# A change to a kernel

A Trainium2 kernel in Tile for eight cores. Each change is traced through the code before it is run; then its result is given, and at the end why.

## The inputs

From the reference program:

~~~python
D_MODEL = 1024
BATCH = 1
SEQ = 256
DEPTH = 1
MLA_HEADS = 8
MLA_NOPE = 64
MLA_ROPE = 32
MLA_V = 64
Q_LORA = 256
KV_LORA = 128
ROPE_THETA = 10000.0
ATTN_Q_BLOCK = 128
MOBA_HEADS = 8
MOBA_HD = 64
MOBA_BLOCK = 256
MOBA_TOPK = 3
MOBA_Q_CHUNK = 16
D_FF = 2816
CONV_W = 3
MIX_W = MLA_HEADS * MLA_V + MOBA_HEADS * MOBA_HD
MOBA_W = MOBA_HEADS * MOBA_HD
IN_COLS = Q_LORA + KV_LORA + MLA_ROPE + 3 * MOBA_W
SPLITS = [Q_LORA, Q_LORA + KV_LORA, Q_LORA + KV_LORA + MLA_ROPE,
          Q_LORA + KV_LORA + MLA_ROPE + MOBA_W, Q_LORA + KV_LORA + MLA_ROPE + 2 * MOBA_W]
EPS = 1e-5
kernel_name = "hymba_mla_moba_deepnorm_convffn"
_first_inputs = setup_float32
_narrow_inputs = setup_float32
~~~

The reference program's inputs, by name, type and shape, before any split over the cores:

~~~text
x: bfloat16 [1, 256, 1024]
w_in: bfloat16 [1, 1024, 1952]
q_norm_g: bfloat16 [1, 256]
w_uq: bfloat16 [1, 256, 768]
kv_norm_g: bfloat16 [1, 128]
w_ukv: bfloat16 [1, 128, 1024]
w_o: bfloat16 [1, 1024, 1024]
ln1_g: bfloat16 [1, 1024]
ln1_b: bfloat16 [1, 1024]
w_up: bfloat16 [1, 1024, 5632]
conv_w: bfloat16 [1, 3, 5632]
conv_b: bfloat16 [1, 5632]
w_down: bfloat16 [1, 2816, 1024]
ln2_g: bfloat16 [1, 1024]
ln2_b: bfloat16 [1, 1024]
~~~

## The kernel

This version passes the check below.

~~~python
import numpy as np
import ml_dtypes
import concourse.bass as bass
import concourse.tile as tile
from concourse import mybir
BF = mybir.dt.bfloat16
F32 = mybir.dt.float32
F32R = mybir.dt.float32r
ALU = mybir.AluOpType
ACTF = mybir.ActivationFunctionType
AX = mybir.AxisListType
ET = mybir.EngineType
NPBF = ml_dtypes.bfloat16
NEG = -1e30
ALPHA = float(2.0 ** 0.25)
EPS = 1e-5
def input_shard_spec():
    ax = ("core_a", "core_b", "hbm")
    return {
        "w_uq": (None, None, ax),
        "w_ukv": (None, None, ax),
        "w_down": (None, ax, None),
    }
def _tables():
    half = 16
    inv = (10000.0 ** (-np.arange(half, dtype=np.float32) / half)).astype(np.float32)
    ang = np.arange(256, dtype=np.float32)[:, None] * inv[None, :]
    cos, sin = np.cos(ang).T, np.sin(ang).T
    rope = np.concatenate([cos, cos, -sin, sin] * 2, 0).astype(np.float32)
    p = np.arange(128)
    q = np.arange(128)[:, None]
    k = np.arange(128)[None, :]
    tab = np.zeros((8, 128, 640), np.float32)
    for h in range(8):
        slope = 2.0 ** (-(h + 1))
        tab[h, :, 128:256] = np.where(k <= q, 0.0, NEG)
        tab[h, :, 256:384] = -slope * (128 + q - k)
        tab[h, :, 384:512] = np.where(k <= q, -slope * (q - k), NEG)
        for t in range(32):
            row = 32 * h + t
            tab[h, row % 128, 512 + 32 * (row // 128) + t] = 1.0
        for b in range(2):
            tab[h, p, 576 + 32 * b + 16 * b + p % 16] = 1.0
    return rope, tab.astype(NPBF)
def kernel(tc, ins, outs):
    nc = tc.nc
    rope_np, tab_np = _tables()
    d_rope = nc.inline_tensor(rope_np, name="c_rope")
    d_tab = nc.inline_tensor(tab_np, name="c_tab")
    x, w_in, w_o = ins["x"], ins["w_in"], ins["w_o"]
    w_up, w_dn = ins["w_up"], ins["w_down"]
    out = outs[0]
    groups = [list(range(8))]
    with (
        tc.sbuf_pool(name="sb", bufs=1) as sb,
        tc.psum_pool(name="psp", bufs=1) as psp,
        nc.allow_non_contiguous_dma(reason="small parameter vectors"),
        tc.manual_schedule(engines={ET.PE, ET.Activation, ET.DVE, ET.Pool, ET.SP}),
    ):
        def ps(bank, shape, dt=F32):
            return psp.tile(shape, dt, tag=f"bank{bank}", name=f"bank{bank}")
        def st(shape, dt, name):
            return sb.tile(shape, dt, name=name)
        mm = nc.tensor.matmul
        x_sb = st([128, 2, 1024], BF, "x_sb")
        wc = st([128, 8, 416], BF, "wc")
        wqkv = st([128, 8, 192], BF, "wqkv")
        wuq_r = st([128, 2, 96], BF, "wuq_r")
        wukv = st([128, 128], BF, "wukv")
        qg = st([128, 2], BF, "qg")
        kvg = st([128, 1], BF, "kvg")
        rope = st([128, 256], F32, "rope")
        tab = st([128, 640], BF, "tab")
        wo = st([128, 8, 1024], BF, "wo")
        gb = st([128, 4, 256], BF, "gb")
        crow = st([8, 352], BF, "crow")
        wup = st([128, 8, 704], BF, "wup")
        wdn = st([128, 3, 1024], BF, "wdn")
        xr = x[0].rearrange("(h p) d -> p h d", p=128)
        wir = w_in[0].rearrange("(k p) c -> p k c", p=128)
        wur = w_up[0].rearrange("(k p) c -> p k c", p=128)
        for hk in range(2):
            nc.sync.dma_start(x_sb[:, :, 512 * hk:512 * hk + 512], xr[:, :, 512 * hk:512 * hk + 512])
            nc.sync.dma_start(wc[:, 4 * hk:4 * hk + 4, :], wir[:, 4 * hk:4 * hk + 4, 0:416])
        pid = nc.sync.partition_id()
        nc.sync.dma_start(wukv[:], ins["w_ukv"][0])
        nc.sync.dma_start(wuq_r[:], ins["w_uq"][0].rearrange("(k p) c -> p k c", p=128))
        nc.sync.dma_start(kvg[:], ins["kv_norm_g"][0].rearrange("(k p) -> p k", p=128))
        nc.sync.dma_start(qg[:], ins["q_norm_g"][0].rearrange("(k p) -> p k", p=128))
        nc.sync.dma_start(rope[:], d_rope[:, :])
        for i in range(3):
            nc.sync.dma_start(wqkv[:, :, 64 * i:64 * i + 64], wir[:, :, bass.ds(416 + 512 * i + pid * 64, 64)])
        nc.sync.dma_start(tab[:], d_tab[bass.ds(pid, 1)].rearrange("o p c -> p (o c)"))
        nc.sync.dma_start(
            crow[0:6, :],
            ins["conv_w"][0].rearrange("q (i c) -> q i c", i=2)[:, :, bass.ds(pid * 352, 352)])
        nc.sync.dma_start(
            crow[6:8, :], ins["conv_b"][0].rearrange("(i c) -> i c", i=2)[:, bass.ds(pid * 352, 352)])
        for hh in range(2):
            nc.sync.dma_start(
                wo[64 * hh:64 * hh + 64, :, :],
                w_o[0, 512 * hh:512 * hh + 512, :].rearrange("(r p) c -> p r c", p=64),
            )
        for i, n in enumerate(("ln1_g", "ln1_b")):
            nc.sync.dma_start(gb[:, i, :], ins[n][0].rearrange("(j o c) -> j o c", j=4, o=1).to_broadcast([4, 32, 256]))
        dm = st([128, 256], BF, "dm")
        nc.vector.memset(dm[:], 0.0)
        nhalf = st([128, 2], F32, "nhalf")
        nc.vector.memset(nhalf[:], -0.5)
        warm = st([128, 1], F32, "warm")
        nc.scalar.activation(warm[:], nhalf[:, 0:1], ACTF.Exp)
        okv = st([128, 2], BF, "okv")
        nc.vector.memset(okv[:, 0:1], 1.0 / 128)
        nc.vector.memset(okv[:, 1:2], 96.0 / 256)
        idf = st([128, 128], F32, "idf")
        nc.gpsimd.memset(idf[:], 1.0)
        nc.gpsimd.affine_select(
            out=idf[:], in_=idf[:], compare_op=ALU.is_equal, fill=0.0, base=0, pattern=[[-1, 128]], channel_multiplier=1)
        ident = st([128, 128], BF, "ident")
        nc.vector.tensor_copy(ident[:], idf[:])
        idr = st([128, 128], F32R, "idr")
        nc.vector.tensor_copy(idr[:], idf[:])
        e32 = st([128, 32], F32, "e32")
        nc.vector.tensor_reduce(e32[:], idf[:].rearrange("p (j t) -> p t j", t=32), AX.X, ALU.add)
        m32 = st([128, 4, 32], F32R, "m32")
        nc.vector.tensor_copy(m32[:], e32[:].rearrange("p (o t) -> p o t", o=1).to_broadcast([128, 4, 32]))
        m32f = m32[:].rearrange("p j t -> p (j t)")
        mask4 = st([128, 4], F32, "mask4")
        nc.vector.tensor_reduce(mask4[:], idf[:].rearrange("p (j t) -> p j t", t=32), AX.X, ALU.add)
        epsr = st([1, 24], F32R, "epsr")
        nc.vector.memset(epsr[:].bitcast(F32), 0.0)
        nc.vector.memset(epsr[:, 2:3].bitcast(F32), 1024 * EPS / ALPHA ** 2)
        one1 = st([1, 128], F32R, "one1")
        nc.vector.memset(one1[:].bitcast(F32), 1.0)
        hg = st([128, 258], BF, "hg")
        nc.vector.memset(hg[:, 0:2], 0.0)
        taps = st([128, 3, 8], F32, "taps")
        nc.vector.memset(taps[:], 0.0)
        def dummies(bank, n):
            d = ps(bank, [128, 256])
            for _ in range(n):
                mm(d[:], dm[:, 0:128], dm[:], start=True, stop=True)
        a2a = st([128, 8, 32], BF, "a2a")
        x1g = [st([128, 8, 4, 32], BF, f"x1g{c}") for c in range(2)]
        rs = {(b, n): st([128, 512], BF, f"rs{b}{n}") for b in range(2) for n in range(2)}
        fin = [st([64, 8, 256], BF, f"fin{i}") for i in range(2)]
        with tc.collective(
            replica_groups=groups,
            shared_outs=[a2a[:], x1g[0][:], x1g[1][:], fin[0][:], fin[1][:]] + [t[:] for t in rs.values()],
            sems=9,
        ) as cc:
            dummies(7, 13)
            xT = st([128, 8, 256], BF, "xT")
            wkr = st([128, 8, 64], BF, "wkr")
            p_kv = ps(0, [128, 256])
            p_cq = [ps(1 + i, [128, 256]) for i in range(2)]
            p_kr = ps(3, [128, 256])
            def x_t(g):
                for kk in range(2):
                    tp = ps(4 + 2 * g + kk, [128, 2, 256], BF)
                    k = 4 * g + 2 * kk
                    for k2 in range(2):
                        for h in range(2):
                            nc.tensor.transpose(
                                tp[:, k2, 128 * h:128 * h + 128], x_sb[:, h, 128 * (k + k2):128 * (k + k2) + 128], ident[:])
                    if kk == 0:
                        nc.vector.tensor_copy(xT[:, k:k + 2, :], tp[:])
                    else:
                        nc.scalar.copy(xT[:, k:k + 2, :], tp[:])
            def kr_w(g):
                s4 = slice(4 * g, 4 * g + 4)
                nc.gpsimd.tensor_copy(wkr[:, s4, 0:32], wc[:, s4, 384:416])
                nc.gpsimd.tensor_copy(wkr[:, s4, 32:48], wc[:, s4, 400:416])
                nc.gpsimd.tensor_copy(wkr[:, s4, 48:64], wc[:, s4, 384:400])
            def part(g, dst, lhs, **kw):
                for k in range(4 * g, 4 * g + 4):
                    mm(dst, lhs(k), xT[:, k, :], start=k == 0, stop=k == 7, **kw)
            l_kv = lambda k: wc[:, k, 256:384]
            l_q0 = lambda k: wc[:, k, 0:128]
            l_q1 = lambda k: wc[:, k, 128:256]
            l_kr = lambda k: wkr[:, k, :]
            wuk = st([128, 64], F32R, "wuk")
            wuq = st([128, 2, 128], F32R, "wuq")
            x_t(0)
            kr_w(0)
            part(0, p_kv[:], l_kv)
            part(0, p_cq[0][:], l_q0)
            x_t(1)
            kr_w(1)
            nc.vector.tensor_copy(wuk[:], wukv[:, 0:64])
            qgf = st([128, 2], F32, "qgf")
            nc.gpsimd.tensor_copy(qgf[:], qg[:])
            nc.gpsimd.tensor_copy(wuq[:, :, 0:96], wuq_r[:])
            nc.gpsimd.tensor_copy(wuq[:, :, 96:112], wuq_r[:, :, 80:96])
            nc.gpsimd.tensor_copy(wuq[:, :, 112:128], wuq_r[:, :, 64:80])
            def part_kr(g):
                for k in range(4 * g, 4 * g + 4):
                    o = 64 * (k % 2)
                    mm(p_kr[o:o + 64, :], wkr[:, k, :], xT[:, k, :], start=k < 2, stop=k > 5, tile_position=(0, o))
            part(0, p_cq[1][:], l_q1)
            part(1, p_kv[:], l_kv)
            part_kr(0)
            for k in (4, 5):
                mm(p_cq[0][:], l_q0(k), xT[:, k, :], start=False, stop=False)
            sq_kv = st([128, 256], BF, "sq_kv")
            nc.scalar.activation(sq_kv[:], p_kv[:], ACTF.Square)
            p_ms = ps(4, [128, 4])
            for h in range(2):
                mm(p_ms[:, h:h + 1], sq_kv[:, 128 * h:128 * h + 128], okv[:, 0:1], start=True, stop=True)
            for k in (6, 7):
                mm(p_cq[0][:], l_q0(k), xT[:, k, :], start=False, stop=k == 7)
            part(1, p_cq[1][:], l_q1)
            part_kr(1)
            ckv = st([128, 256], F32R, "ckv")
            nc.vector.tensor_scalar(ckv[:], p_kv[:], kvg[:], None, ALU.mult)
            tms = st([128, 4], F32, "tms")
            nc.vector.tensor_scalar(tms[:, 0:2], p_ms[:, 0:2], EPS, None, ALU.add)
            rk = st([128, 2], F32R, "rk")
            nc.gpsimd.tensor_tensor(rk[:], tms[:, 0:2], nhalf[:], ALU.pow)
            ckvb = st([128, 256], BF, "ckvb")
            nc.gpsimd.tensor_copy(ckvb[:], ckv[:].bitcast(F32))
            cq = st([128, 2, 256], F32R, "cq")
            sq_q = st([128, 2, 256], BF, "sq_q")
            nc.scalar.activation(cq[:, 0, :], p_cq[0][:], ACTF.Copy, scale=qgf[:, 0:1])
            nc.scalar.activation(sq_q[:, 0, :], p_cq[0][:], ACTF.Square)
            p_k = ps(5, [128, 256])
            mm(p_k[0:64, :], wuk[:], ckv[:], start=True, stop=True)
            nc.vector.tensor_scalar(cq[:, 1, :], p_cq[1][:], qg[:, 1:2], None, ALU.mult)
            kraw = st([64, 256], F32, "kraw")
            nc.scalar.copy(kraw[:], p_k[0:64, :])
            nc.scalar.activation(sq_q[:, 1, :], p_cq[1][:], ACTF.Square)
            ukr = st([128, 256], F32R, "ukr")
            nc.vector.tensor_tensor(ukr[:], p_kr[:], rope[:], ALU.mult)
            p_rk = ps(7, [128, 256])
            for h in range(2):
                mm(p_rk[0:64, 128 * h:128 * h + 128], rk[:, h:h + 1].to_broadcast([128, 64]), idr[:], start=True, stop=True)
            p_q = ps(6, [128, 256])
            for i in range(2):
                mm(p_q[:], wuq[:, i, :], cq[:, i, :], start=i == 0, stop=i == 1)
            p_k2 = ps(3, [128, 256])
            mm(p_k2[64:128, :], m32f[:, 64:128], ukr[:], start=True, stop=True, tile_position=(0, 64))
            for h in range(2):
                for i in range(2):
                    mm(p_ms[:, 2 + h:3 + h], sq_q[:, i, 128 * h:128 * h + 128], okv[:, 1:2], start=i == 0, stop=i == 1)
            kT1 = st([128, 256], F32R, "kT1")
            qT1 = st([128, 256], F32R, "qT1")
            nc.vector.tensor_tensor(kT1[0:64, :], kraw[:], p_rk[0:64, :], ALU.mult)
            nc.scalar.copy(qT1[0:64, :], p_q[0:64, :])
            nc.vector.tensor_scalar(tms[:, 2:4], p_ms[:, 2:4], 96.0 * EPS, None, ALU.add)
            rq = st([128, 2], F32, "rq")
            nc.gpsimd.tensor_tensor(rq[:], tms[:, 2:4], nhalf[:], ALU.pow)
            nc.scalar.copy(kT1[64:128, :], p_k2[64:128, :])
            nc.vector.tensor_tensor(qT1[64:128, :], p_q[64:128, :], rope[64:128, :], ALU.mult)
            p_qk = ps(0, [128, 256])
            for k in range(4):
                mm(p_qk[:], wqkv[:, k, 0:128], xT[:, k, :], start=k == 0, stop=False)
            units = [(0, 1), (0, 0), (1, 1), (1, 0)]
            S = {}
            def score(u, qT, kT):
                h, t = u
                nk = 128 * (t + 1)
                s = S[u] = ps({(0, 1): 1, (0, 0): 2, (1, 1): 6, (1, 0): 7}[u], [128, nk])
                a0 = 256 * h + 256 - nk
                mm(s[:], ident[:], tab[:, a0:a0 + nk], start=True, stop=False, skip_group_check=True)
                mm(s[:], qT[:, 128 * t:128 * t + 128], kT[:, 0:nk], start=False, stop=True, skip_group_check=True)
            score(units[0], qT1, kT1)
            score(units[1], qT1, kT1)
            for k in range(4, 8):
                mm(p_qk[:], wqkv[:, k, 0:128], xT[:, k, :], start=False, stop=k == 7)
            qT2 = st([64, 256], BF, "qT2")
            kT2 = st([64, 256], BF, "kT2")
            p_v = ps(5, [128, 4, 64])
            for h in range(2):
                for k in range(8):
                    mm(p_v[:, h, :], xT[:, k, 128 * h:128 * h + 128], wqkv[:, k, 128:192], start=k == 0, stop=k == 7)
            for h in range(2):
                mm(p_v[:, 2 + h, :], ckvb[:, 128 * h:128 * h + 128], wukv[:, 64:128], start=True, stop=True)
            nm, pr, rsum = {}, {}, {}
            def maxes(u):
                h, t = u
                nm[u] = st([128, 1], F32, f"nm{h}{t}")
                nc.vector.tensor_reduce(nm[u][:], S[u][:], AX.X, ALU.max, negate=True)
                if h == 0:
                    nc.vector.tensor_scalar(nm[u][:], nm[u][:], rq[:, t:t + 1], None, ALU.mult)
            def expo(u):
                h, t = u
                pr[u] = st([128, 128 * (t + 1)], BF, f"pr{h}{t}")
                rsum[u] = st([128, 1], F32, f"rsum{h}{t}")
                nc.scalar.activation(
                    pr[u][:], S[u][:], ACTF.Exp, bias=nm[u][:], scale=1.0 if h else rq[:, t:t + 1], accum_out=rsum[u][:])
            def recip(u):
                nc.vector.reciprocal(rsum[u][:], rsum[u][:])
            def norm(u):
                nc.vector.tensor_scalar(pr[u][:], pr[u][:], rsum[u][:], 1.0 / ALPHA, ALU.mult, ALU.mult)
            v_sb = st([128, 4, 64], BF, "v_sb")
            pT, tps = {}, {}
            p_o = {}
            oT = st([128, 256], BF, "oT")
            def trans(u):
                h, t = u
                tps[u] = ps({(0, 1): 0, (0, 0): 3, (1, 1): 1, (1, 0): 2}[u], [128, t + 1, 128], BF)
                for kt in range(t + 1):
                    nc.tensor.transpose(tps[u][:, kt, :], pr[u][:, 128 * kt:128 * kt + 128], ident[:])
            def evac(u, cp):
                h, t = u
                pT[u] = st([128, t + 1, 128], BF, f"pT{h}{t}")
                cp(pT[u][:], tps[u][:])
            def pv(u):
                h, t = u
                p_o[u] = ps({(0, 1): 4, (0, 0): 5, (1, 1): 6, (1, 0): 7}[u], [128, 128])
                for kt in range(t + 1):
                    v = v_sb[:, 2 + kt, :] if h == 0 else v_sb[:, kt, :]
                    mm(p_o[u][64 * h:64 * h + 64, :], v, pT[u][:, kt, :], start=kt == 0, stop=kt == t)
            def oev(u, cp):
                h, t = u
                cp(oT[64 * h:64 * h + 64, 128 * t:128 * t + 128], p_o[u][64 * h:64 * h + 64, :])
            u0, u1, u2, u3 = units
            maxes(u0)
            expo(u0)
            nc.vector.tensor_copy(kT2[:], p_qk[64:128, :])
            nc.scalar.activation(qT2[:], p_qk[0:64, :], ACTF.Copy, scale=0.125)
            score(u2, qT2, kT2)
            score(u3, qT2, kT2)
            maxes(u1)
            expo(u1)
            for h in range(2):
                nc.vector.tensor_scalar(v_sb[:, 2 + h, :], p_v[:, 2 + h, :], rk[:, h:h + 1].bitcast(F32), None, ALU.mult)
            recip(u0)
            maxes(u2)
            expo(u2)
            norm(u0)
            trans(u0)
            maxes(u3)
            expo(u3)
            recip(u1)
            norm(u1)
            dummies(4, 3)
            trans(u1)
            recip(u2)
            norm(u2)
            recip(u3)
            norm(u3)
            evac(u0, nc.scalar.copy)
            nc.scalar.copy(v_sb[:, 0:2, :], p_v[:, 0:2, :])
            evac(u1, nc.scalar.copy)
            trans(u2)
            evac(u2, nc.vector.tensor_copy)
            pv(u0)
            trans(u3)
            evac(u3, nc.scalar.copy)
            oev(u0, nc.vector.tensor_copy)
            pv(u1)
            pv(u2)
            oev(u1, nc.scalar.copy)
            pv(u3)
            oev(u2, nc.vector.tensor_copy)
            oev(u3, nc.scalar.copy)
            nc.scalar.activation(warm[:], rsum[u3][:], ACTF.Silu)
            nc.vector.tensor_copy(wup[0:1, 0, 351:353], oT[64:65, 0:2])
            nc.sync.dma_start(wup[:, :, 352:704], wur[:, :, bass.ds(2816 + pid * 352, 352)])
            nc.sync.dma_start(wup[:, :, 0:352], wur[:, :, bass.ds(pid * 352, 352)])
            inc = cc.remote_dma_broadcast_einops(
                a2a[:], oT[:].rearrange("p (s t) -> p s t", s=8), remote_sem=cc.sems[0], rearrange="R p S t -> S p R t")
            cc.wait_inc(cc.sems[0], inc, acquire=[a2a[:]])
            tq = ps(0, [128, 3, 8], BF)
            for m in range(3):
                w = 128 if m < 2 else 96
                nc.tensor.transpose(tq[0:w, m, :], crow[:, 128 * m:128 * m + w], ident[0:8, 0:8])
            p_mix = ps(1, [128, 256])
            for j in range(4):
                for h in range(2):
                    mm(p_mix[32 * j:32 * j + 32, :], tab[:, 512 + 32 * h:544 + 32 * h], x_sb[:, h, 256 * j:256 * j + 256],
                       start=h == 0, stop=False, tile_position=(0, 32 * j), skip_group_check=True)
            p_st1 = ps(2, [128, 24])
            mm(p_st1[:], one1[:], epsr[:], start=True, stop=False, skip_group_check=True)
            dummies(3, 1)
            nc.vector.tensor_copy(taps[:, 0:2, :], tq[:, 0:2, :])
            nc.vector.tensor_copy(taps[0:96, 2, :], tq[0:96, 2, :])
            upt = st([128, 3, 4], F32, "upt")
            nc.vector.tensor_scalar(
                upt[:], taps[:].rearrange("p m (q i) -> p m q i", i=2)[:, :, :, 1], 1.0 / ALPHA, None, ALU.mult)
            diag = st([128, 3, 128], BF, "diag")
            for q in range(3):
                nc.vector.tensor_scalar(diag[:, q, :], ident[:], taps[:, 2, 2 * q:2 * q + 1], None, ALU.mult)
            def layer_norm(p_in, p_st, gi, dst, nm_, done, dum=None):
                bst = st([128, 6], F32, "bst" + nm_)
                nc.vector.bn_stats(bst[:], p_in)
                bsx = st([128, 4, 6], F32R, "bsx" + nm_)
                nc.vector.tensor_tensor(
                    bsx[:], bst[:].rearrange("p (o s) -> p o s", o=1).to_broadcast([128, 4, 6]),
                    mask4[:].rearrange("p (j o) -> p j o", o=1).to_broadcast([128, 4, 6]), ALU.mult)
                if dum:
                    dummies(3, dum[0])
                mm(p_st[:], m32f, bsx[:].rearrange("p j s -> p (j s)"), start=False, stop=True, skip_group_check=True)
                if dum:
                    dummies(3, dum[1])
                mv = st([128, 2], F32, "mv" + nm_)
                nc.vector.bn_aggr(mv[:], p_st[:])
                rs_ = st([128, 1], F32, "rs_" + nm_)
                nc.gpsimd.tensor_tensor(rs_[:], mv[:, 1:2], nhalf[:, 0:1], ALU.pow)
                t1 = st([128, 256], F32, "t1" + nm_)
                nc.vector.scalar_tensor_tensor(t1[:], p_in, mv[:, 0:1], gb[:, gi, :], ALU.subtract, ALU.mult)
                if done is None:
                    nc.vector.scalar_tensor_tensor(dst[:], t1[:], rs_[:], gb[:, gi + 1, :], ALU.mult, ALU.add)
                    return
                for c in range(2):
                    cs = slice(128 * c, 128 * c + 128)
                    nc.vector.scalar_tensor_tensor(
                        dst[:, cs], t1[:, cs], rs_[:], gb[:, gi + 1, cs], ALU.mult, ALU.add)
                    done(c)
            for r in range(8):
                for j in range(4):
                    mm(p_mix[32 * j:32 * j + 32, :], a2a[:, r, :], wo[:, r, 256 * j:256 * j + 256],
                       start=False, stop=r == 7, tile_position=(0, 32 * j), skip_group_check=True)
            x1l = st([128, 256], BF, "x1l")
            def send_x1(c):
                tp = ps(4 + c, [128, 128], BF)
                nc.tensor.transpose(tp[:], x1l[:, 128 * c:128 * c + 128], ident[:])
                x1T = st([128, 4, 32], BF, f"x1T{c}")
                nc.scalar.copy(x1T[:].rearrange("p j t -> p (j t)"), tp[:])
                inc = cc.remote_dma_broadcast_einops(
                    x1g[c][:], x1T[:], remote_sem=cc.sems[1 + c], repeat="R p k t -> S p R k t")
                cc.wait_inc(cc.sems[1 + c], inc, acquire=[x1g[c][:]])
            layer_norm(p_mix[:], p_st1, 0, x1l, "1", send_x1, (0, 8))
            p_dn = ps(6, [128, 256])
            mm(p_dn[:], ident[:], x1l[:], start=True, stop=False, skip_group_check=True)
            p_st2 = ps(7, [128, 24])
            mm(p_st2[:], one1[:], epsr[:], start=True, stop=False, skip_group_check=True)
            dummies(3, 8)
            nc.gpsimd.tensor_copy(wdn[0:1, 0, 0:1], x1g[1][0:1, 0, 0, 0:1])
            nc.sync.dma_start(wdn[:, 0:2, :], w_dn[0, 0:256, :].rearrange("(m p) c -> p m c", p=128))
            nc.sync.dma_start(wdn[0:96, 2, :], w_dn[0, 256:352, :])
            for i, n in enumerate(("ln2_g", "ln2_b")):
                nc.sync.dma_start(gb[:, 2 + i, :], ins[n][0].rearrange("(j o c) -> j o c", j=4, o=1).to_broadcast([4, 32, 256]))
            act = st([128, 3, 256], BF, "act")
            HP = {}
            def up(m, i, c):
                w = 128 if m < 2 else 96
                if c == 0:
                    HP[m, i] = ps({(0, 1): 0, (0, 0): 1, (1, 1): 2, (1, 0): 4, (2, 1): 5, (2, 0): 3}[m, i], [128, 256])
                c0 = 352 * i + 128 * m
                for j in range(4):
                    mm(HP[m, i][0:w, :], wup[:, 2 * j + c, c0:c0 + w], x1g[c][:, :, j, :],
                       start=c == 0 and j == 0, stop=c == 1 and j == 3)
            def conv(m, i):
                w = 128 if m < 2 else 96
                y = st([128, 256], BF, f"y{m}{i}")
                hp = HP[m, i]
                tap = lambda q: upt[0:w, m, q:q + 1] if i else taps[0:w, m, 2 * q:2 * q + 1]
                nc.scalar.activation(y[0:w, :], hp[0:w, :], ACTF.Identity, bias=tap(3), scale=tap(2))
                nc.vector.scalar_tensor_tensor(y[0:w, 1:256], hp[0:w, 0:255], tap(1), y[0:w, 1:256], ALU.mult, ALU.add)
                nc.vector.scalar_tensor_tensor(y[0:w, 2:256], hp[0:w, 0:254], tap(0), y[0:w, 2:256], ALU.mult, ALU.add)
                return y
            def silu(m, src, **kw):
                w = 128 if m < 2 else 96
                sg = st([128, 256], BF, f"sg{m}")
                nc.scalar.activation(sg[0:w, :], src[0:w, :], ACTF.Silu, **kw)
                return sg
            def gate_conv_pe():
                pc = ps(0, [128, 256])
                for q in range(3):
                    mm(pc[0:96, :], diag[0:96, q, 0:96], hg[0:96, q:q + 256], start=q == 0, stop=q == 2)
                return silu(2, pc, bias=taps[0:96, 2, 6:7])
            def gate_mul(m, y, sg):
                w = 128 if m < 2 else 96
                nc.vector.tensor_tensor(
                    act[0:w, m, :].rearrange("p (b s a) -> p s b a", b=2, s=8),
                    sg[0:w, :].rearrange("p (s b a) -> p s b a", b=2, s=8),
                    y[0:w, :].rearrange("p (s b a) -> p s b a", b=2, s=8), ALU.mult)
            up(0, 1, 0)
            up(0, 0, 0)
            up(0, 1, 1)
            yu0 = conv(0, 1)
            up(0, 0, 1)
            yg0 = conv(0, 0)
            up(1, 1, 0)
            up(1, 1, 1)
            yu1 = conv(1, 1)
            sg0 = silu(0, yg0)
            gate_mul(0, yu0, sg0)
            up(1, 0, 0)
            up(1, 0, 1)
            yg1 = conv(1, 0)
            up(2, 1, 0)
            up(2, 1, 1)
            yu2 = conv(2, 1)
            sg1 = silu(1, yg1)
            gate_mul(1, yu1, sg1)
            up(2, 0, 0)
            up(2, 0, 1)
            nc.scalar.copy(hg[0:96, 2:258], HP[2, 0][0:96, :])
            part = {}
            def down(ms, b, n, dp):
                for m in ms:
                    w = 128 if m < 2 else 96
                    wd = 512 // len(dp)
                    for i, d in enumerate(dp):
                        mm(d[:], act[0:w, m, 128 * b:128 * b + 128], wdn[0:w, m, 512 * n + wd * i:512 * n + wd * i + wd],
                           start=m == 0, stop=m == 2)
            def send(b, n, dp):
                pt = st([128, 512], BF, f"part{b}{n}")
                if len(dp) == 2:
                    nc.vector.tensor_copy(pt[:, 0:256], dp[0][:])
                    nc.scalar.copy(pt[:, 256:512], dp[1][:])
                elif n == 0:
                    nc.scalar.copy(pt[:], dp[0][:])
                else:
                    nc.vector.tensor_copy(pt[:], dp[0][:])
                sem = cc.sems[3 + 2 * b + n]
                inc = cc.remote_dma_broadcast_einops(
                    rs[b, n][:], pt[:], remote_sem=sem, rearrange="R (S a) c -> S (R a) c")
                cc.wait_inc(sem, inc, acquire=[rs[b, n][:]])
            d00, d01, d10 = [ps(1, [128, 512])], [ps(2, [128, 512])], [ps(4, [128, 512])]
            d11 = [ps(3, [128, 256]), ps(5, [128, 256])]
            down([0], 0, 0, d00)
            down([0], 0, 1, d01)
            sg2 = gate_conv_pe()
            gate_mul(2, yu2, sg2)
            down([1], 0, 0, d00)
            down([1], 0, 1, d01)
            down([0, 1], 1, 0, d10)
            down([2], 0, 0, d00)
            send(0, 0, d00)
            down([2], 0, 1, d01)
            send(0, 1, d01)
            down([2], 1, 0, d10)
            send(1, 0, d10)
            down([0, 1, 2], 1, 1, d11)
            send(1, 1, d11)
            for b in range(2):
                for n in range(2):
                    for jj in range(2):
                        j = 2 * n + jj
                        mm(p_dn[32 * j:32 * j + 32, :], tab[:, 576 + 32 * b:608 + 32 * b], rs[b, n][:, 256 * jj:256 * jj + 256],
                           start=False, stop=b == 1, tile_position=(0, 32 * j), skip_group_check=True)
            yl = st([128, 256], BF, "yl")
            layer_norm(p_dn[:], p_st2, 2, yl, "2", None)
            for i in range(2):
                inc = cc.remote_dma_broadcast_einops(
                    fin[i][:], yl[64 * i:64 * i + 64, :], remote_sem=cc.sems[7 + i], repeat="R p f -> S p R f")
                cc.wait_inc(cc.sems[7 + i], inc, acquire=[fin[i][:]])
        ov = out[0].rearrange("(r t) (j c) -> j t r c", t=32, j=4)
        for j in range(4):
            (nc.sync if j % 2 == 0 else nc.scalar).dma_start(ov[j], fin[j // 2][32 * (j % 2):32 * (j % 2) + 32, :, :])
~~~

## The check

Each version is built for the chip and then run in the instruction-level simulator with its race detector on. The run must end, and the outputs must be finite and agree with the reference within bounds. A version can fail by a data race, a semaphore race, a deadlock, NaN or inf, wrong values, a read of memory that it has not written, or a refusal by the build. The simulator fills memory that was never written with NaN and refuses most reads of bytes that still belong to an earlier tile. Tile gives a tile its slot at its first write; tiles of one tag take their slots in the order in which the code first writes them, while other ready work may be reordered; a deadlock over slots is found when the kernel is built.

## Change 1, to the kernel above

~~~diff
--- before.py
+++ after.py
@@ -72,7 +72,8 @@
         rope = st([128, 256], F32, "rope")
         tab = st([128, 640], BF, "tab")
         wo = st([128, 8, 1024], BF, "wo")
-        gb = st([128, 4, 256], BF, "gb")
+        gb = st([128, 2, 256], BF, "gb")
+        gb2 = st([128, 2, 128], BF, "gb2")
         crow = st([8, 352], BF, "crow")
         wup = st([128, 8, 704], BF, "wup")
         wdn = st([128, 3, 1024], BF, "wdn")
@@ -127,7 +128,16 @@
         m32f = m32[:].rearrange("p j t -> p (j t)")
         mask4 = st([128, 4], F32, "mask4")
         nc.vector.tensor_reduce(mask4[:], idf[:].rearrange("p (j t) -> p j t", t=32), AX.X, ALU.add)
-        epsr = st([1, 24], F32R, "epsr")
+        e16 = st([128, 16], F32, "e16")
+        nc.vector.tensor_reduce(e16[:], idf[:].rearrange("p (g a) -> p a g", a=16), AX.X, ALU.add)
+        m16 = st([128, 8, 16], F32R, "m16")
+        nc.vector.tensor_copy(m16[:], e16[:].rearrange("p (o a) -> p o a", o=1).to_broadcast([128, 8, 16]))
+        mask8 = st([128, 8], F32, "mask8")
+        nc.vector.tensor_reduce(mask8[:], idf[:].rearrange("p (g a) -> p g a", a=16), AX.X, ALU.add)
+        pick = st([128, 2, 64], BF, "pick")
+        nc.gpsimd.tensor_copy(
+            pick[:].rearrange("p b (j a) -> p b j a", a=16), ident[:].rearrange("p (j b a) -> p b j a", b=2, a=16))
+        epsr = st([1, 48], F32R, "epsr")
         nc.vector.memset(epsr[:].bitcast(F32), 0.0)
         nc.vector.memset(epsr[:, 2:3].bitcast(F32), 1024 * EPS / ALPHA ** 2)
         one1 = st([1, 128], F32R, "one1")
@@ -143,11 +153,11 @@
         a2a = st([128, 8, 32], BF, "a2a")
         x1g = [st([128, 8, 4, 32], BF, f"x1g{c}") for c in range(2)]
         rs = {(b, n): st([128, 512], BF, f"rs{b}{n}") for b in range(2) for n in range(2)}
-        fin = [st([64, 8, 256], BF, f"fin{i}") for i in range(2)]
+        fin = {(b, jh): st([128, 512], BF, f"fin{b}{jh}") for b in range(2) for jh in range(2)}
         with tc.collective(
             replica_groups=groups,
-            shared_outs=[a2a[:], x1g[0][:], x1g[1][:], fin[0][:], fin[1][:]] + [t[:] for t in rs.values()],
-            sems=9,
+            shared_outs=[a2a[:], x1g[0][:], x1g[1][:]] + [t[:] for t in [*rs.values(), *fin.values()]],
+            sems=11,
         ) as cc:
             dummies(7, 13)
             xT = st([128, 8, 256], BF, "xT")
@@ -372,7 +382,7 @@
                     mm(p_mix[32 * j:32 * j + 32, :], tab[:, 512 + 32 * h:544 + 32 * h], x_sb[:, h, 256 * j:256 * j + 256],
                        start=h == 0, stop=False, tile_position=(0, 32 * j), skip_group_check=True)
             p_st1 = ps(2, [128, 24])
-            mm(p_st1[:], one1[:], epsr[:], start=True, stop=False, skip_group_check=True)
+            mm(p_st1[:], one1[:], epsr[:, 0:24], start=True, stop=False, skip_group_check=True)
             dummies(3, 1)
             nc.vector.tensor_copy(taps[:, 0:2, :], tq[:, 0:2, :])
             nc.vector.tensor_copy(taps[0:96, 2, :], tq[0:96, 2, :])
@@ -400,9 +410,6 @@
                 nc.gpsimd.tensor_tensor(rs_[:], mv[:, 1:2], nhalf[:, 0:1], ALU.pow)
                 t1 = st([128, 256], F32, "t1" + nm_)
                 nc.vector.scalar_tensor_tensor(t1[:], p_in, mv[:, 0:1], gb[:, gi, :], ALU.subtract, ALU.mult)
-                if done is None:
-                    nc.vector.scalar_tensor_tensor(dst[:], t1[:], rs_[:], gb[:, gi + 1, :], ALU.mult, ALU.add)
-                    return
                 for c in range(2):
                     cs = slice(128 * c, 128 * c + 128)
                     nc.vector.scalar_tensor_tensor(
@@ -422,16 +429,20 @@
                     x1g[c][:], x1T[:], remote_sem=cc.sems[1 + c], repeat="R p k t -> S p R k t")
                 cc.wait_inc(cc.sems[1 + c], inc, acquire=[x1g[c][:]])
             layer_norm(p_mix[:], p_st1, 0, x1l, "1", send_x1, (0, 8))
-            p_dn = ps(6, [128, 256])
-            mm(p_dn[:], ident[:], x1l[:], start=True, stop=False, skip_group_check=True)
-            p_st2 = ps(7, [128, 24])
-            mm(p_st2[:], one1[:], epsr[:], start=True, stop=False, skip_group_check=True)
+            p_dn = [ps(6 + b, [128, 128]) for b in range(2)]
+            for b in range(2):
+                for hh in range(2):
+                    mm(p_dn[b][64 * hh:64 * hh + 64, :], pick[:, b, :], x1l[:, 128 * hh:128 * hh + 128],
+                       start=True, stop=False, tile_position=(0, 64 * hh), skip_group_check=True)
             dummies(3, 8)
             nc.gpsimd.tensor_copy(wdn[0:1, 0, 0:1], x1g[1][0:1, 0, 0, 0:1])
             nc.sync.dma_start(wdn[:, 0:2, :], w_dn[0, 0:256, :].rearrange("(m p) c -> p m c", p=128))
             nc.sync.dma_start(wdn[0:96, 2, :], w_dn[0, 256:352, :])
             for i, n in enumerate(("ln2_g", "ln2_b")):
-                nc.sync.dma_start(gb[:, 2 + i, :], ins[n][0].rearrange("(j o c) -> j o c", j=4, o=1).to_broadcast([4, 32, 256]))
+                for hh in range(2):
+                    nc.sync.dma_start(
+                        gb2[64 * hh:64 * hh + 64, i, :],
+                        ins[n][0].rearrange("(j h o c) -> h j o c", j=4, h=2, o=1)[hh].to_broadcast([4, 16, 128]))
             act = st([128, 3, 256], BF, "act")
             HP = {}
             def up(m, i, c):
@@ -518,27 +529,64 @@
             gate_mul(2, yu2, sg2)
             down([1], 0, 0, d00)
             down([1], 0, 1, d01)
-            down([0, 1], 1, 0, d10)
+            down([0], 1, 0, d10)
             down([2], 0, 0, d00)
             send(0, 0, d00)
             down([2], 0, 1, d01)
             send(0, 1, d01)
-            down([2], 1, 0, d10)
+            down([1, 2], 1, 0, d10)
             send(1, 0, d10)
             down([0, 1, 2], 1, 1, d11)
             send(1, 1, d11)
+            p_st2 = [ps(b, [128, 48]) for b in range(2)]
             for b in range(2):
+                mm(p_st2[b][:], one1[:], epsr[:], start=True, stop=False, skip_group_check=True)
+            bst2, bsx2, mv2, rs2, t12, yl = ([st([128, w], d, f"{nm_}{b}") for b in range(2)] for nm_, w, d in (
+                ("bst2", 6, F32), ("bsx2", 48, F32R), ("mv2", 2, F32), ("rs2", 1, F32), ("t12", 128, F32), ("yl", 128, BF)))
+            def summed(b):
                 for n in range(2):
                     for jj in range(2):
-                        j = 2 * n + jj
-                        mm(p_dn[32 * j:32 * j + 32, :], tab[:, 576 + 32 * b:608 + 32 * b], rs[b, n][:, 256 * jj:256 * jj + 256],
-                           start=False, stop=b == 1, tile_position=(0, 32 * j), skip_group_check=True)
-            yl = st([128, 256], BF, "yl")
-            layer_norm(p_dn[:], p_st2, 2, yl, "2", None)
-            for i in range(2):
-                inc = cc.remote_dma_broadcast_einops(
-                    fin[i][:], yl[64 * i:64 * i + 64, :], remote_sem=cc.sems[7 + i], repeat="R p f -> S p R f")
-                cc.wait_inc(cc.sems[7 + i], inc, acquire=[fin[i][:]])
-        ov = out[0].rearrange("(r t) (j c) -> j t r c", t=32, j=4)
-        for j in range(4):
-            (nc.sync if j % 2 == 0 else nc.scalar).dma_start(ov[j], fin[j // 2][32 * (j % 2):32 * (j % 2) + 32, :, :])
+                        for hh in range(2):
+                            o = 64 * hh + 32 * n
+                            mm(p_dn[b][o:o + 32, :], tab[:, 576 + 32 * jj:608 + 32 * jj],
+                               rs[b, n][:, 256 * jj + 128 * hh:256 * jj + 128 * hh + 128],
+                               start=False, stop=jj == 1, tile_position=(0, o), skip_group_check=True)
+                nc.vector.bn_stats(bst2[b][:], p_dn[b][:])
+            def masked(b):
+                nc.vector.tensor_tensor(
+                    bsx2[b][:].rearrange("p (g s) -> p g s", s=6),
+                    bst2[b][:].rearrange("p (o s) -> p o s", o=1).to_broadcast([128, 8, 6]),
+                    mask8[:].rearrange("p (g o) -> p g o", o=1).to_broadcast([128, 8, 6]), ALU.mult)
+                mm(p_st2[b][:], m16[:].rearrange("p g a -> p (g a)"), bsx2[b][:], start=False, stop=True, skip_group_check=True)
+            def aggr(b):
+                nc.vector.bn_aggr(mv2[b][:], p_st2[b][:])
+                nc.gpsimd.tensor_tensor(rs2[b][:], mv2[b][:, 1:2], nhalf[:, 0:1], ALU.pow)
+            def centre(b):
+                nc.vector.scalar_tensor_tensor(t12[b][:], p_dn[b][:], mv2[b][:, 0:1], gb2[:, 0, :], ALU.subtract, ALU.mult)
+            def scale(b):
+                nc.vector.scalar_tensor_tensor(yl[b][:], t12[b][:], rs2[b][:], gb2[:, 1, :], ALU.mult, ALU.add)
+            def share(b, jh):
+                sem, inc = cc.sems[7 + 2 * b + jh], 0
+                for hh in range(2):
+                    inc += cc.remote_dma_broadcast_einops(
+                        fin[b, jh][:].rearrange("p (j h c) -> p h j c", h=2, c=128)[:, hh, :, :],
+                        yl[b][64 * hh + 32 * jh:64 * hh + 32 * jh + 32, :].rearrange_multi_partition("(j a) c -> j a c", a=16),
+                        remote_sem=sem, repeat="R j a c -> S (R a) j c")
+                cc.wait_inc(sem, inc, acquire=[fin[b, jh][:]])
+            summed(0)
+            masked(0)
+            summed(1)
+            aggr(0)
+            masked(1)
+            centre(0)
+            aggr(1)
+            scale(0)
+            centre(1)
+            scale(1)
+            for b in range(2):
+                for jh in range(2):
+                    share(b, jh)
+        ov = out[0].rearrange("(r b a) (h c) -> b h r a c", b=2, a=16, h=2)
+        for b in range(2):
+            for jh in range(2):
+                (nc.sync if jh == 0 else nc.scalar).dma_start(ov[b, jh], fin[b, jh][:])
~~~

### Trace

1. The diff, in order.
 - `gb` shrinks to [128,2,256]; `gb2` [128,2,128] is new.
 - New constants: `e16`, `m16`, `mask8`, `pick`; `epsr` grows to 48 columns.
 - `fin` becomes four [128,512] tiles; `shared_outs` follows; `sems` goes from 9 to 11.
 - The first norm's eps matmul takes `epsr[:, 0:24]`; the `done is None` branch goes.
 - `p_dn` becomes two [128,128] tiles in banks 6 and 7, seeded through `pick`.
 - The ln2 loads fill `gb2` in halves.
 - `down` of bank 4 is split [0], then [1, 2].
 - `p_st2` becomes two [128,48] tiles in banks 0 and 1; the second norm is written out per b.
 - `share` sends two broadcasts per semaphore 7..10; the output view changes.

2. `gb`: the remaining readers are `gb[:, gi, :]` and `gb[:, gi + 1, cs]` with gi=0, so indices 0 and 1. Both are loaded early by the ln1 loop. The only call with gi=2 is removed, and so is the only call with `done` None. No index leaves the tile.

3. `gb2`: `"(j h o c) -> h j o c"` with j=4, h=2, o=1 over 1024 gives c=128. `[hh]` is [4,1,128], broadcast to [4,16,128], 64 rows for `gb2[64*hh:64*hh+64, i, :]`. Row 64hh+16j+a gets features 256j+128hh+c. All 128 rows and both i are written before `centre` and `scale` read them.

4. Constants. `e16[p,a]` sums idf over g, so it is 1 where p%16=a. `m16` repeats it 8 times: 128 columns. `mask8[p,g]` is 1 where p//16=g. `pick[:, b, 16j+a]` is `ident[:, 32j+16b+a]`; the copy is on GpSimd between SBUF tiles, dims 2×4×16 on both sides. `ident` is written above it by `nc.vector.tensor_copy(ident[:], idf[:])`. Every column is filled.

5. Seed. x1l has row 32j+t, columns 256. The output of `mm(p_dn[b][64*hh:...], pick[:, b, :], x1l[:, 128*hh:...])` at row 64hh+16j+a is x1l[32j+16b+a, 128hh+c]. For b=1, hh=1, j=3, a=15: row 127 from x1l row 127, columns 128..255. Does the second `start=True` in a bank wipe the first? The Trainium skill's PSUM page says a first matmul clears bits over the bank times the quadrants it writes; hh=0 covers quadrants 0-1 and hh=1 covers 2-3. Both halves keep their bits set on columns 0..127. `tile_position=(0, 64*hh)` agrees with the output's start partition.

6. Banks 6 and 7. Their earlier tiles are `p_o[u2]` and `p_o[u3]`, evacuated by `oev` before the a2a exchange that x1l depends on. From here to the end `up`, `gate_conv_pe`, `down` and `dummies(3, 8)` use banks 0 to 5 only. The accumulators stay undisturbed.

7. Sum over cores. rs[b,n] has row 16R+a and columns 512n+c. In the table, columns 576..591 hold p%16 and 592..607 are zero; 608..623 are zero and 624..639 hold p%16. jj=0 therefore adds into rows 0..15 of the quadrant and zero into the rest; jj=1 adds into rows 16..31. With o=64hh+32n, row o+16jj+a equals 64hh+16j+a for j=2n+jj. The data columns 256jj+128hh match step 5. First trip: b=0,n=0,jj=0,hh=0, rows 0..31. Middle: n=1,jj=0,hh=1, o=96, data columns 128..255. Last: n=1,jj=1,hh=1, o=96, data columns 384..511. No `start=True` intervenes, so everything accumulates on the seed.

8. `down`: start is m==0 and stop m==2. The split [0] then [1, 2] keeps order in bank 4. Does act slice 1 or 2 exist by then? `gate_mul(1,...)` and `gate_mul(2,...)` stand above both. The first write of `d10` in bank 4 still follows `conv(1, 0)`, which reads HP[1,0]. Nothing is lost.

9. `p_st2` in banks 0 and 1. Bank 0 last held `pc`, read by `silu(2, pc, ...)`; bank 1 held d00, read by `nc.scalar.copy(pt[:], dp[0][:])` in `send(0, 0, ...)`. Both readers precede the new first writes in code and wait for nothing later, so the slots free. The eps matmul with `start=True` covers 128 rows and 48 columns; `masked(b)` adds with `start=False`.

10. Statistics. 128 elements per row give 6 numbers. `bsx2[p,g,s]` keeps them in slot g=p//16, and m16 delivers to row m the slots of every row with equal p%16: eight rows, 8×128=1024 features. Does the eps constant still fit? Column 2 holds 1024·EPS/ALPHA², added to one squared-deviation sum, and the total count remains 1024, so the variance gains EPS/ALPHA² as before. bsx2 is F32R of 48 columns, epsr [1,48]; shapes agree. The stationary and moving dtypes both stay F32R.

11. The order `summed(0) masked(0) summed(1) aggr(0) masked(1) centre(0) ...`: each DVE or PE step reads tiles filled earlier. `aggr` reads p_st2[b] after `masked(b)`; `scale` reads rs2 written on GpSimd, a cross-engine edge that Tile tracks. GpSimd `pow` reads mv2 and nhalf, both SBUF. The six-name unpack matches six entries, and tile names `yl0`, `yl1` and the like are distinct.

12. `share`. yl[b] rows 64hh+32jh..+31 are j=2jh, 2jh+1 with a 0..15. The target `[:, hh, :, :]` of `"p (j h c) -> p h j c"` has free shape [2,128] on 128 rows (R a). For hh=0 and 1 the written columns are disjoint, {0..127, 256..383} and {128..255, 384..511}, so fin is completely written.

13. Source shape: `rearrange_multi_partition("(j a) c -> j a c", a=16)` gives partitions in two dims. The DMA page of the Trainium skill warns that a later SBUF dim stepping whole partitions mis-addresses. Does that strike here? The pattern goes through `remote_dma_broadcast_einops`, which already accepts partition splits such as `"R (S a) c -> S (R a) c"`; whether it emits separate descriptors per j is in lines not printed. The method is specially named for several partition dims. This stays the open risk.

14. Semaphores. Indices 7+2b+jh are 7,8,9,10, within 11. Each gets two broadcasts, and `inc +=` sums both before a single `wait_inc(sem, inc, acquire=...)`. The DMA page's warning about two transfers sharing a semaphore concerns waits for a partial count; here only the total is waited for, and no later increment reuses that semaphore.

15. Output. `"(r b a) (h c) -> b h r a c"` gives r=8, c=512; ov[b,jh] is 8×16×512 against fin [128,512]. Row 16r+a is token 32r+16b+a, and column 256j'+128h+c is feature 512jh+256j'+128h+c. The same kind of folded shape passes in the ln1 loads. The four pairs cover the output once each. Space: fin falls from 8192 to 4096 bytes per partition, and the additions are small.

16. Weighing: layouts, bits, banks and counts all close. The riskiest new access is the two-dimensional partition source in `share`, supported only by its dedicated method rather than by a printed line; a refusal or an addressing error there would come first. The forecast is a pass, with that reservation.

Verdict before the run: it passes the check (chance of passing: 77 in 100).

### Result

The version passed the check.

## Why change 1 passed

A near version read memory that it had not written, or went out of bounds:

~~~text
concourse.bass_interp.WorkerFailure: Worker process crashed during simulation: 2 (exit code 1), 3 (exit code 1), 4 (exit code 1), 5 (exit code 1), 6 (exit code 1), 7 (exit code 1)
Worker 2 raised RuntimeError: Attempt to read data for sbuf tensor fin_175 (id: 41) accessed memory that's uninitialized
(The other workers' errors are in this exception's `raised`, and on stderr.)
~~~

From that version to this one (the hunks that bear on the fault; 6 others are left out):

~~~diff
--- before.py
+++ after.py
@@ -4,6 +4,4 @@
 import concourse.tile as tile
 from concourse import mybir
-from concourse.libnrt import PhysicalAddress, logical_to_physical_core_id
-from concourse.replica_groups import get_dma_mask_from_physical
 BF = mybir.dt.bfloat16
 F32 = mybir.dt.float32
@@ -146,9 +154,9 @@
         x1g = [st([128, 8, 4, 32], BF, f"x1g{c}") for c in range(2)]
         rs = {(b, n): st([128, 512], BF, f"rs{b}{n}") for b in range(2) for n in range(2)}
-        fin = st([128, 8, 256], BF, "fin")
+        fin = {(b, jh): st([128, 512], BF, f"fin{b}{jh}") for b in range(2) for jh in range(2)}
         with tc.collective(
             replica_groups=groups,
-            shared_outs=[a2a[:], x1g[0][:], x1g[1][:], fin[:]] + [t[:] for t in rs.values()],
-            sems=9,
+            shared_outs=[a2a[:], x1g[0][:], x1g[1][:]] + [t[:] for t in [*rs.values(), *fin.values()]],
+            sems=11,
         ) as cc:
             dummies(7, 13)
@@ -521,32 +530,63 @@
             down([1], 0, 0, d00)
             down([1], 0, 1, d01)
-            down([0, 1], 1, 0, d10)
+            down([0], 1, 0, d10)
             down([2], 0, 0, d00)
             send(0, 0, d00)
             down([2], 0, 1, d01)
             send(0, 1, d01)
-            down([2], 1, 0, d10)
+            down([1, 2], 1, 0, d10)
             send(1, 0, d10)
             down([0, 1, 2], 1, 1, d11)
             send(1, 1, d11)
+            p_st2 = [ps(b, [128, 48]) for b in range(2)]
             for b in range(2):
+                mm(p_st2[b][:], one1[:], epsr[:], start=True, stop=False, skip_group_check=True)
+            bst2, bsx2, mv2, rs2, t12, yl = ([st([128, w], d, f"{nm_}{b}") for b in range(2)] for nm_, w, d in (
+                ("bst2", 6, F32), ("bsx2", 48, F32R), ("mv2", 2, F32), ("rs2", 1, F32), ("t12", 128, F32), ("yl", 128, BF)))
+            def summed(b):
                 for n in range(2):
                     for jj in range(2):
-                        j = 2 * n + jj
-                        mm(p_dn[32 * j:32 * j + 32, :], tab[:, 576 + 32 * b:608 + 32 * b], rs[b, n][:, 256 * jj:256 * jj + 256],
-                           start=False, stop=b == 1, tile_position=(0, 32 * j), skip_group_check=True)
-            yl = st([128, 256], BF, "yl")
-            layer_norm(p_dn[:], p_st2, 2, yl, "2", None)
-            for arm in tc.SwitchCoreId([ET.Pool], n=512):
-                rank = arm.logical % 8
-                phys = [logical_to_physical_core_id(arm.logical - rank + r, arm.node_id_4) for r in range(8)]
-                dst = PhysicalAddress.from_phys(phys[0], node_id=arm.node_id_4)
-                mask = [get_dma_mask_from_physical(p, phys[0]) for p in phys]
-                cc.remote_dma(
-                    fin[:, rank, :], yl[:], remote_sem=cc.sems[7], pid=dst.pnc, routing_id=dst.rid,
-                    dma_engine_mask=mask[rank])
-                if rank == 0:
-                    cc.wait_inc(cc.sems[7], sum(m.bit_count() for m in mask), acquire=[fin[:]])
-        ov = out[0].rearrange("(r t) (j c) -> j t r c", t=32, j=4)
-        for j in range(4):
-            (nc.sync if j % 2 == 0 else nc.scalar).dma_start(ov[j], fin[32 * j:32 * j + 32, :, :])
+                        for hh in range(2):
+                            o = 64 * hh + 32 * n
+                            mm(p_dn[b][o:o + 32, :], tab[:, 576 + 32 * jj:608 + 32 * jj],
+                               rs[b, n][:, 256 * jj + 128 * hh:256 * jj + 128 * hh + 128],
+                               start=False, stop=jj == 1, tile_position=(0, o), skip_group_check=True)
+                nc.vector.bn_stats(bst2[b][:], p_dn[b][:])
+            def masked(b):
+                nc.vector.tensor_tensor(
+                    bsx2[b][:].rearrange("p (g s) -> p g s", s=6),
+                    bst2[b][:].rearrange("p (o s) -> p o s", o=1).to_broadcast([128, 8, 6]),
+                    mask8[:].rearrange("p (g o) -> p g o", o=1).to_broadcast([128, 8, 6]), ALU.mult)
+                mm(p_st2[b][:], m16[:].rearrange("p g a -> p (g a)"), bsx2[b][:], start=False, stop=True, skip_group_check=True)
+            def aggr(b):
+                nc.vector.bn_aggr(mv2[b][:], p_st2[b][:])
+                nc.gpsimd.tensor_tensor(rs2[b][:], mv2[b][:, 1:2], nhalf[:, 0:1], ALU.pow)
+            def centre(b):
+                nc.vector.scalar_tensor_tensor(t12[b][:], p_dn[b][:], mv2[b][:, 0:1], gb2[:, 0, :], ALU.subtract, ALU.mult)
+            def scale(b):
+                nc.vector.scalar_tensor_tensor(yl[b][:], t12[b][:], rs2[b][:], gb2[:, 1, :], ALU.mult, ALU.add)
+            def share(b, jh):
+                sem, inc = cc.sems[7 + 2 * b + jh], 0
+                for hh in range(2):
+                    inc += cc.remote_dma_broadcast_einops(
+                        fin[b, jh][:].rearrange("p (j h c) -> p h j c", h=2, c=128)[:, hh, :, :],
+                        yl[b][64 * hh + 32 * jh:64 * hh + 32 * jh + 32, :].rearrange_multi_partition("(j a) c -> j a c", a=16),
+                        remote_sem=sem, repeat="R j a c -> S (R a) j c")
+                cc.wait_inc(sem, inc, acquire=[fin[b, jh][:]])
+            summed(0)
+            masked(0)
+            summed(1)
+            aggr(0)
+            masked(1)
+            centre(0)
+            aggr(1)
+            scale(0)
+            centre(1)
+            scale(1)
+            for b in range(2):
+                for jh in range(2):
+                    share(b, jh)
+        ov = out[0].rearrange("(r b a) (h c) -> b h r a c", b=2, a=16, h=2)
+        for b in range(2):
+            for jh in range(2):
+                (nc.sync if jh == 0 else nc.scalar).dma_start(ov[b, jh], fin[b, jh][:])
~~~

The easiest break was the last exchange. Every core copies all of `fin` to `out`, so every byte of it must arrive on every core, and the copy must come after.

In the near version, each arm calls `cc.remote_dma` with `pid=dst.pnc`. `dst` comes from `phys[0]`, so all eight slices go to the rank-0 core. The wait is declared only under `if rank == 0`. Yet the reads `dma_start(ov[j], fin[32 * j:32 * j + 32, :, :])` stand outside any arm and run on all cores. On the others nothing writes `fin`, which matches "accessed memory that's uninitialized" on `fin_175`. The listed workers are 2 to 7.

Here `share` pushes with `repeat="R j a c -> S (R a) j c"`, so each receiver gets rows 16R+a from all eight senders: 8×16=128 rows. The loop over `hh` fills columns 0..127 and 256..383, then 128..255 and 384..511. `inc +=` adds both counts, and `cc.wait_inc(sem, inc, acquire=[fin[b, jh][:]])` makes the output copy wait for the sum on each core. That rule about acquire is a settled fact of the tools; the read refusal is the checker's. The near fault on a chip is not run.

The trace in hindsight. The forecast was right. Step 12, with step 14, decided it: full coverage of `fin` and one wait for the summed count. Recounted: 8×128=1024 features in step 10, and 4096 bytes for the four `fin` tiles in step 15. Step 13 left open whether `rearrange_multi_partition` addresses both partition dims correctly, on lines not printed; the pass settles that for the builder and simulator only, and the chip was not run. The trace tested who writes `fin` by shape, but did not say outright that a push reaches all eight receivers, which is the point the near version breaks.

To carry over. When the final exchange or its destination tile changes, check for each core that reads the tile that some sender writes all its rows and columns there, and that the declared wait on that core covers every send.
